# Two-layer block of recurrent, retention and attention branches with routed experts

A Trainium2 kernel in Tile, and a series of changes to it. Each change is traced through the code, then its result is given.

The kernel runs two layers, each a modulated norm, an LRU, a retention and an attention branch merged through gates, and a routed mixture of 32 experts. The weights of `Dense` pass through `raw` tiles into `whi` and `wlo` halves in `ws` slots, and the tensor engine accumulates the products in eight PSUM slots. In `moe` the experts go in pairs: `gather` and `slots` build one-hot selections, `into` and `down` apply the weights that `Experts.load` streams into a ring of tags, and `combine` adds the rows back. Tokens beyond `CAP = 64` per expert are handled by `moe_rest`, a dynamic `tc.For_i` loop over `nblk` blocks placed at the middle pair. Tracked reads and writes and the per-tag slot counts order the engines, and `tc.keep_in_program_order` pins chosen instructions.

## The inputs

The reference program's inputs, by name, type and shape:

~~~text
x: float32 [1, 256, 1024]
c: float32 [1, 1024]
ctx: float32 [1, 256, 1024]
c_ctx: float32 [1024]
w_mod: float32 [2, 1024, 6144]
b_mod: float32 [2, 6144]
norm1_g: float32 [2, 1024]
norm2_g: float32 [2, 1024]
w_in: float32 [2, 1024, 9728]
lru_conv_w: float32 [2, 4, 1024]
lru_conv_b: float32 [2, 1024]
lru_wa: float32 [2, 2, 16, 64, 64]
lru_ba: float32 [2, 2, 1024]
lru_wx: float32 [2, 2, 16, 64, 64]
lru_bx: float32 [2, 2, 1024]
lru_lambda: float32 [2, 2, 1024]
ret_lambda: float32 [2, 2, 8]
attn_sink: float32 [2, 16]
w_branch_a: float32 [2, 1024, 1024]
w_branch_b: float32 [2, 1024, 1024]
w_branch_c: float32 [2, 1024, 1024]
w_out: float32 [2, 1024, 1024]
router_group_w: float32 [2, 1024, 4]
router_group_b: float32 [2, 4]
router_expert_w: float32 [2, 1024, 32]
router_expert_b: float32 [2, 32]
expert_w_gate: float32 [2, 32, 1024, 512]
expert_w_up: float32 [2, 32, 1024, 512]
expert_w_down: float32 [2, 32, 512, 1024]
final_norm_g: float32 [1024]
~~~

## The kernel

This version passes the check below. Parts that the changes do not touch are left out, as marked.

~~~python
import collections
import math
from contextlib import ExitStack
import numpy as np
import concourse.bass as bass
import concourse.tile as tile
from concourse import mybir
from concourse._compat import with_exitstack
F32 = mybir.dt.float32
F32R = mybir.dt.float32r
I32 = mybir.dt.int32
AF = mybir.ActivationFunctionType
ALU = mybir.AluOpType
AX = mybir.AxisListType
P = 128
D = 1024
KT = D // P
SEG = 256
DEPTH = 2
EPS = 1e-6
D_IN = 9728
C_AX, C_AY, C_BQ, C_BK, C_BV, C_BG, C_CQ, C_CK, C_CV, C_GATE = (
    0, 1024, 2048, 2560, 3072, 4096, 5120, 6144, 6400, 6656)
NE = 32
DE = 512
CAP = 64
NEG = -1e30
RET_ORDER = [[[], [], [], [], ["k0", "q0", "v0", "g0", "v1", "g1", "k1", "q1", "v2", "g2", "v3", "g3"]],
             [["k0"], ["v0"], ["v1"], ["v2"], ["k1", "q0", "g0", "q1", "g1", "g2", "v3", "g3"]]]
RET_ORDER = [[[(s[0], int(s[1])) for s in part] for part in parts] for parts in RET_ORDER]
# ... lines 31 to 33 left out
    def put(name, a):
        a = np.asarray(a, f32).reshape(P, -1)
        at[name] = (sum(c.shape[1] for c in cols), a.shape[1])
        cols.append(a)
    def inv(dim):
        return (f32(10000.0) ** (-(np.arange(0, dim, 2, dtype=f32) / f32(dim)))).astype(f32)
# ... lines 40 to 70 left out
def body(ctx: ExitStack, tc: tile.TileContext, A, cst, at, out):
    nc = tc.nc
    sb = ctx.enter_context(tc.tile_pool(name="sb", bufs=1))
    psp = ctx.enter_context(tc.tile_pool(name="psp", bufs=8, space=bass.MemoryType.PSUM))
    BUFS = {"uT": 4, "yhl": 4, "y32": 2, "mg": 2, "raw": 2, "ws": 6, "dc": 1, "t4": 7, "t2": 11, "da": 1}
    SIZE = {"uT": 2048, "yhl": 2048, "y32": 2048, "mg": 2048, "raw": 2048, "ws": 1024, "dc": 2048, "t4": 1024,
            "t2": 512, "da": 640}
    cnt = [0]
    def T(tag, shape, dt=F32, name=None):
        cnt[0] += 1
        n = int(np.prod(shape[1:]))
        if tag in BUFS:
            assert n <= SIZE[tag], (tag, shape)
            return sb.tile(list(shape), dt, tag=tag, bufs=BUFS[tag], name=f"{name or tag}_{cnt[0]}",
                           padded_shape=[P, *shape[1:]] if shape[0] != P else None)
        return sb.tile(list(shape), dt, tag=tag, name=f"{name or tag}_{cnt[0]}")
    def S(shape, dt=F32, name="sm", bufs=2):
        cnt[0] += 1
        return sb.tile(list(shape), dt, tag=name, bufs=bufs, name=f"{name}_{cnt[0]}")
    def PS(shape, name="ps"):
        cnt[0] += 1
        return psp.tile(list(shape), F32, tag="ps", bufs=8, name=f"{name}_{cnt[0]}")
    act, dve, pool, pe = nc.scalar, nc.vector, nc.gpsimd, nc.tensor
    NCOL, NDR, NDA = cst.shape[1], at["cosa"][0], at["id"][0]
    cs = sb.tile([P, NCOL - NDA], F32, tag="cst", name="cst")
    nc.sync.dma_start(cs, cst[:, NDA:])
    dcs = {}
    def load_tables():
        dcs["r"] = T("dc", [P, NDR], name="dcr")
        nc.sync.dma_start(dcs["r"], cst[:, :NDR])
        dcs["a"] = T("da", [P, at["am"][0] - NDR], name="dca")
        nc.sync.dma_start(dcs["a"], cst[:, NDR:at["am"][0]])
    def load_mask():
        am = T("t2", [P, 2, P], name="am")
        nc.sync.dma_start(am, cst[:, at["am"][0]:NDA].rearrange("p (t n) -> p t n", t=2))
        dve.tensor_copy(amr, am)
# ... lines 107 to 111 left out
    amr = sb.tile([P, 2, P], F32R, tag="amr", name="amr")
    ident = C("id")
    identr = sb.tile([P, P], F32R, tag="identr", name="identr")
    dve.tensor_copy(identr, ident)
    ones = sb.tile([P, P], F32, tag="ones", name="ones")
    dve.memset(ones, 1.0)
    mhalf = sb.tile([P, 16], F32, tag="mhalf", name="mhalf")
    dve.memset(mhalf, -0.5)
    def rsqrt(dst, src, scale, n):
        pool.tensor_scalar(dst, src, scale, EPS, op0=ALU.mult, op1=ALU.add)
        pool.tensor_tensor(dst, dst, mhalf[:, :n].rearrange("p (a b) -> p a b", b=dst.shape[2])
                           if len(dst.shape) == 3 else mhalf[:, :n], op=ALU.pow)
    hd = tc.dram_tile([SEG, D], F32, name="h_dram")
    hx = tc.dram_tile([2 * SEG, D], F32, name="h_mid_dram")
    def src_rows(L, t):
        if L == 0:
            return A["ctx"][0, t * P:(t + 1) * P] if t < 2 else A["x"][0, (t - 2) * P:(t - 1) * P]
        return hd[(t - 2) * P:(t - 1) * P]
    class Dense:
        def __init__(self, seq):
            self.seq, self.at, self.raws, self.parts, self.held = seq, 0, {}, {}, 0
        def halves(self, i, kh):
            self.load(i)
            raw = self.raws[i][:, 4 * kh:4 * kh + 4]
            hi = T("ws", [P, 4, 256], F32R, name="whi")
            lo = T("ws", [P, 4, 256], F32R, name="wlo")
            ins = act.copy(hi, raw), dve.tensor_sub(lo, raw, hi.bitcast(F32))
            if i < self.held:
                for x in ins:
                    tc.keep_in_program_order(x)
            his, los = self.parts.setdefault(i, ([], []))
            his.append(hi)
            los.append(lo)
        def load(self, upto):
            for i in range(len(self.raws), min(upto + 1, len(self.seq))):
                w2d, c0 = self.seq[i]
                self.raws[i] = T("raw", [P, 8, 256])
                nc.sync.dma_start(self.raws[i], w2d[:, c0:c0 + 256].rearrange("(k p) n -> p k n", p=P))
        def split(self, upto):
            for i in range(len(self.parts), min(upto + 1, len(self.seq))):
                for kh in range(2):
                    self.halves(i, kh)
        def ahead(self):
            self.load(self.at + 1)
            self.split(self.at)
# ... lines 157 to 163 left out
        def T(self, x, n0, n1):
            xhi, xlo = x
            his, los = self.step()
            ps = [PS([P, n1 - n0], "pT") for _ in range(2)]
            for kh in range(2):
                for j in range(2):
                    for k in range(4):
                        kk = 4 * kh + k
                        wh, wl = his[kh][:, k, j * P:(j + 1) * P], los[kh][:, k, j * P:(j + 1) * P]
                        pe.matmul(ps[j], wh, xhi(kk)[:, n0:n1], start=kk == 0, stop=False)
                        pe.matmul(ps[j], wh, xlo(kk)[:, n0:n1], start=False, stop=False)
                        pe.matmul(ps[j], wl, xhi(kk)[:, n0:n1], start=False, stop=kk == 7)
                    tick()
            return ps
# ... lines 178 to 232 left out
        def br(x, nm):
            return [s for dc in range(4) for s in ((w, C_GATE + D * x + 256 * dc), (A[nm][L], 256 * dc))]
        def cq(g):
            return [(w, C_CQ + 256 * g)]
# ... lines 237 to 241 left out
    sT = sb.tile([P, 8, 32], F32, tag="sT", name="sT")
# ... lines 243 to 251 left out
    for t in range(4):
        hs[t] = T("t4", [P, D], name="h0")
        nc.sync.dma_start(hs[t], src_rows(0, t))
    def load_mod0(i, half, kq, tag):
        w = T(tag, [P, 4, 512], name="wmod")
        nc.sync.dma_start(w, A["w_mod"][0, :, i * D + 512 * half:i * D + 512 * half + 512]
                          .rearrange("(p k) n -> p k n", k=8)[:, 4 * kq:4 * kq + 4])
        return w
    def load_mod(L, i, kq, tag):
        w = T(tag, [P, 2, D], name="wmod")
        nc.sync.dma_start(w, A["w_mod"][L, :, i * D:(i + 1) * D]
                          .rearrange("(p k) n -> p k n", k=8)[:, 2 * kq:2 * kq + 2])
        return w
    def load_bias(L, i):
        bt = T("t2", [P, SEG], name="bmod")
        pool.memset(bt, 0.0)
        for m in range(2):
            src = A["b_mod"][L, i * D:(i + 1) * D]
            if L == 0 and i < 2:
                nc.sync.dma_start(bt[m::32, :].rearrange("g (h n) -> g h n", h=2),
                                  src.rearrange("(h g n) -> g h n", h=2, g=4))
            else:
                nc.sync.dma_start(bt[m::32, :], src.rearrange("(g n) -> g n", g=4))
        return bt
    wmod, bmod = {}, {}
    rows, lam_all = [T("t2", [96, P], name="rows") for _ in range(DEPTH)], T("t2", [P, 64], name="lam")
    sinkb = sb.tile([P, 32], F32, tag="sinkb", name="sinkb")
    def load_small(n):
# ... lines 280 to 283 left out
        L = 0 if n < 2 else 1
# ... lines 285 to 300 left out
    def vectors(L):
        ps = PS([P, 96])
        pe.transpose(ps, rows[L], ident[:96, :96])
        vt = sb.tile([P, 96], F32, tag=f"vec{L}", name=f"vec{L}")
# ... lines 305 to 308 left out
    sp = sb.tile([P, 64], F32, tag="sp", name="sp")
    spm = sb.tile([P, 2, 32], F32, tag="spm", name="spm")
    nsp = sb.tile([P, 32], F32, tag="nsp", name="nsp")
    def softplus():
        mx, ab, kf, r, e, w = (T("t2", [P, 64], name=f"spx{i}") for i in range(6))
        ki = T("t2", [P, 64], I32, name="spi")
        MAGIC = 12582912.0
# ... lines 316 to 339 left out
        dve.tensor_scalar(nsp, sp[:, 32:64], -1.0, None, op0=ALU.mult)
    mod_d = [[tc.dram_tile([2, D], F32, name=f"modd{L}_{i}") for i in range(6)] for L in range(DEPTH)]
    modT = [[None] * 6 for _ in range(DEPTH)]
    def mod_vec(L, i):
        ps = PS([P, SEG], "psmod")
        bt = None
        for kh in range(2):
            ws = [load_mod(L, i, 2 * kh + n, "mg") for n in range(2)]
            if kh:
                bt = load_bias(L, i)
            yield
            for k in range(4):
                for g in range(4):
                    tc.keep_in_program_order(
                        pe.matmul(ps[32 * g:32 * g + 32], sT[:, 4 * kh + k], ws[k // 2][:, k % 2, g * SEG:(g + 1) * SEG],
                                  start=kh + k == 0, stop=kh == 1 and k == 3, tile_position=(0, 32 * g)))
            yield
        mr = T("t2", [P, SEG], name="modrow")
        dve.tensor_add(mr, ps, bt)
        yield
        if i < 2:
            pt = PS([P, 2, P], "pst")
            for c in range(2):
                pe.transpose(pt[:, c], mr[:, c * P:(c + 1) * P], ident)
            mt = S([P, 2, 4, 2], name=f"modT{i}", bufs=2)
            dve.tensor_copy(mt.rearrange("p m g c -> p c g m"),
                            pt.rearrange("p c (g x) -> p c g x", g=4)[:, :, :, 0:2])
            modT[L][i] = mt.rearrange("p m g c -> p m (g c)")
        else:
            for m in range(2):
                nc.sync.dma_start(mod_d[L][i][m].rearrange("(g n) -> g n", g=4), mr[m::32, :])
        yield
    def mod_half(half):
        pss = [PS([P, P], "psmod") for _ in range(2)]
        for i in (1, 0):
            for kq in range(2):
                w = wmod.pop((i, half, kq))
                for k in range(4):
                    for g in range(4):
                        pe.matmul(pss[i][32 * g:32 * g + 32], sT[:, 4 * kq + k], w[:, k, g * P:(g + 1) * P],
                                  start=kq + k == 0, stop=kq == 1 and k == 3, tile_position=(0, 32 * g))
        for i in (1, 0):
            mr = T("t2", [P, P], name="modrow")
# ... lines 383 to 387 left out
            dve.tensor_copy(modT[0][i][:, :, 4 * half:4 * half + 4].rearrange("p m g -> p g m"),
                            pt.rearrange("p (g x) -> p g x", g=4)[:, :, 0:2])
    def bcast(dst, dram_row):
        nc.sync.dma_start(dst, bass.AP(tensor=dram_row.tensor, offset=dram_row.offset, ap=[[0, P], [1, D]]))
    soon, pend, fills, ticks, rate = collections.deque(), collections.deque(), [iter(())], [0], [1.0]
# ... lines 393 to 401 left out
    def drain():
        while soon:
            soon.popleft()()
        while pend:
            pend.popleft()()
    def staged(units, step):
        rows = collections.defaultdict(list)
        for u, stages in enumerate(units):
            for off, order, fn in stages:
                rows[u * step + off].append((order, u, fn))
        return [[f for _, _, f in sorted(rows[n], key=lambda r: r[:2])] for n in range(min(rows), max(rows) + 1)]
    def push(rows):
        for fs in rows:
            pend.append(lambda fs=fs: [f() for f in fs])
    def split(dst_hi, dst_lo, src):
        act.copy(dst_hi, src)
        dve.tensor_sub(dst_lo, src, dst_hi.bitcast(F32))
    def rope_T(ps, scale, n0, kind, name, then=None, dst=None):
        x = T("t2", [P, 512], name=name) if dst is None else dst
        act.activation(x[:, n0:], ps, AF.Copy, scale=scale)
        def rest():
            pr = PS([P, SEG], "prot")
            pe.matmul(pr, C("rot" + kind), x[:, SEG:], start=True, stop=True)
            tmp = T("t2", [P, SEG], name="rtmp")
            dve.tensor_mul(tmp, pr, C("sin" + kind))
            dve.tensor_mul(x[:, SEG:], x[:, SEG:], C("cos" + kind))
            dve.tensor_add(x[:, SEG:], x[:, SEG:], tmp)
            if then:
                then(x)
        soon.append(rest)
        return x
    def rms_scale(x, junk):
        ss = S([P, 1], name="ss", bufs=4)
        act.activation(junk, x, AF.Square, accum_out=ss)
        rs = S([P, 1], name="rs", bufs=4)
        rsqrt(rs, ss, 1.0 / D, 1)
        return rs
    def norm1(L, hs):
        xs = {}
        xt = [T("uT", [P, 2, D], name="xn") for _ in range(2)]
        rs = {}
        xs = {t: xt[t // 2][:, t % 2] for t in range(4)}
        if L:
            s4, r4 = S([P, 4, 2], name="n1s", bufs=1), S([P, 4, 1], name="n1r", bufs=1)
            for n in range(2):
                cc = slice(512 * n, 512 * n + 512)
                for t in range(4):
                    act.activation(xs[t][:, cc], hs[t][:, cc], AF.Square, accum_out=s4[:, t, n:n + 1])
            for b in range(2):
                sl = slice(2 * b, 2 * b + 2)
                dve.tensor_reduce(r4[:, sl], s4[:, sl], axis=AX.X, op=ALU.add)
                rsqrt(r4[:, sl], r4[:, sl], 1.0 / D, 2)
            for t in range(4):
                tc.keep_in_program_order(dve.tensor_scalar(xs[t], hs[t], r4[:, t], None, op0=ALU.mult))
        for t in range(0 if L else 5):
            if t < 4:
                rs[t] = rms_scale(hs[t], xs[t])
            if t:
                if t % 2:
                    act.activation(xs[t - 1], hs[t - 1], AF.Copy, scale=rs[t - 1])
                else:
                    dve.tensor_scalar(xs[t - 1], hs[t - 1], rs[t - 1], None, op0=ALU.mult)
        hi, lo = [], []
        for _ in range(2):
            hi.append(T("uT", [P, 4, 512], F32R, name="uhi"))
            lo.append(T("uT", [P, 4, 512], F32R, name="ulo"))
        us, early = {}, modT[L][0] is None
        pss = [PS([P, 4, P], "psu") for _ in range(8)]
        for t in range(4):
            for k in range(8):
                pe.transpose(pss[k][:, t], xs[t][:, k * P:(k + 1) * P], ident)
        for k in range(8):
            us[k] = pss[k]
            if early:
                if k % 2 == 0:
                    u2 = T("t4", [P, 2, 4, P], name="u")
                us[k] = u2[:, k % 2]
                (act.copy if k % 2 else dve.tensor_copy)(us[k], pss[k])
# ... lines 480 to 483 left out
        def modulate(half, n):
            if early:
                mod_half(half)
            s1, ck = modT[L][0], slice(4 * half, 4 * half + n)
            dve.scalar_tensor_tensor(a1[:, :, ck], modT[L][1][:, :, ck], 1.0, vt[:, None, ck].to_broadcast([P, 2, n]),
                                     op0=ALU.add, op1=ALU.mult)
            for k in range(4 * half, 4 * half + n):
                if L and k in (0, 4):
                    dns[L].halves(0, k // 4)
                u = us[k] if early else T("t2", [P, 4, P], name="u")
                act.activation(u[:, 0:2], us[k][:, 0:2], AF.Identity, scale=a1[:, 1, k:k + 1], bias=s1[:, 1, k:k + 1])
                dve.tensor_scalar(u[:, 2:4], us[k][:, 2:4], a1[:, 0, k:k + 1], s1[:, 0, k:k + 1],
                                  op0=ALU.mult, op1=ALU.add)
                split(hi[k // 4][:, k % 4], lo[k // 4][:, k % 4], u.rearrange("p t n -> p (t n)"))
        if L:
            dns[L].held = 2
        modulate(0, 4 if early else 8)
        if early:
            dns[0].between = lambda: modulate(1, 4)
            vectors(1)
            softplus()
        return (lambda k: hi[k // 4][:, k % 4]), (lambda k: lo[k // 4][:, k % 4])
    lru_w = {}
    def load_lru_w(L, c):
        wb = lru_w[L, c] = T("t4", [P, 2, 4, P], name="lruw")
        if L:
            tc.keep_in_program_order(dve.memset(wb, 0.0))
        else:
            pool.memset(wb, 0.0)
        for di in range(2):
            for ty, nm in enumerate(("lru_wa", "lru_wx")):
                for par in range(2):
                    nc.sync.dma_start(
                        wb[64 * par:64 * par + 64, :, 2 * di + ty, 64 * par:64 * par + 64],
                        A[nm][L, di, 4 * c + par:4 * c + 4:2].rearrange("k i j -> i k j"))
    def lru(L, dn, u, q0, between):
        vt = vec[L]
        y = [T("y32", [P, 4, 512], name="ya") for _ in range(2)]
        for c in range(4):
            lru_block(L, dn, u, q0, vt, y, c)
            between(c)
        return y
    def lru_block(L, dn, x, q0, vt, y, c):
        px, py = dn.first(x) if dn.at == 0 and q0 == 0 else (dn.T(x, 0, 512), None)
        if L and c == 0:
            load_lru_w(1, 0)
        wb = lru_w.pop((L, c))
        if c < 3:
            load_lru_w(L, c + 1)
        us = []
        for kk in range(2):
            k = 2 * c + kk
            u = T("t2", [P, 2, SEG], name="lu")
            pxv = px[kk].rearrange("p (s n) -> p s n", s=2)
            act.activation(u, pxv, AF.Identity, scale=vt[:, 8 + 16 + k:8 + 16 + k + 1], bias=vt[:, 40 + k:41 + k])
            for j in (0, 1, 3):
                s = j - 2
                a, b = max(0, -s), SEG - max(0, s)
                dve.scalar_tensor_tensor(u[:, :, a:b], pxv[:, :, a + s:b + s], vt[:, 8 + 8 * j + k:9 + 8 * j + k],
                                         u[:, :, a:b], op0=ALU.mult, op1=ALU.add)
            us.append(u.rearrange("p s n -> p (s n)"))
        st = {}
        def gates(kk, di):
            if not st:
                tags = ("yhl", "mg", "mg") if L and c % 2 else ("yhl",) * 3
                st.update((n, T(tag, [P, 4, 512], name="l" + n)) for n, tag in zip("TQG", tags))
# ... lines 550 to 575 left out
        def root():
            act.activation(st["T"], st["T"], AF.Sqrt, scale=-1.0)
# ... lines 578 to 601 left out
    def retention(L, dn, x, q0):
# ... lines 603 to 678 left out
        K, Q, V = {}, {}, {}
# ... lines 680 to 684 left out
        def queries(c):
            pq = dn.T(x, q0, 512)
            for i in range(2):
                Q[2 * c + i] = rope_T(pq[i], 1.0, q0, "r", "rq")
        def values(pr):
            V[pr] = T("t4", [P, 4, 256], name="rv")
            for b, ps in enumerate(dn.N(x, 0, 4)):
                act.copy(V[pr][:, 2 * b:2 * b + 2], ps)
# ... lines 693 to 704 left out
        def early(c):
            for op, i in RET_ORDER[L][c]:
                run[op](i)
# ... lines 708 to 714 left out
    def attention(L, dn, x, q0):
# ... lines 716 to 766 left out
        def flip(d, on_act):
            pt = PS([P, 4, P], "pat")
            for j in range(4):
                pe.transpose(pt[:, j], d["p"][:, j * P:(j + 1) * P], ident)
            d["pT"] = T("t2", [P, 4, P], name="apT")
            if on_act:
                act.copy(d["pT"], pt)
            else:
                dve.tensor_copy(d["pT"], pt)
# ... lines 776 to 797 left out
        def unit(d, g, hg, ts, more):
            units.append([(0, 0, lambda: score(d, g, hg, ts)), (1, 3, lambda: scale(d, ts)),
                          (2, 2, lambda n=len(units): flip(d, n % 2 == 0))] + more)
        for g in range(4):
            for s in range(q0 // SEG, 2):
                G = {}
                for hg in range(4):
                    ds = [{} for _ in range(1 if s == 0 else 2)]
                    def val(G=G, ds=ds, g=g, hg=hg, s=s):
                        value(G, [[ds[0]["pT"][:, 2 * i + kt] for kt in range(2)] for i in range(2)] if s == 0
                              else [[d["pT"][:, kt] for kt in range(4)] for d in ds], g, hg)
# ... lines 809 to 830 left out
        return ys, query
    def split_y(y, q0, tag="yhl"):
        res = {}
        def part(k):
# ... lines 835 to 842 left out
        return get, [[lambda k=k: part(k), lambda k=k: part(k + 1)] for k in range(0, 8, 2)]
    def gate(dn, u, q0):
        ths = []
        for p in dn.T(u, q0, 512):
# ... lines 847 to 849 left out
        return ths
    def product(x, dc, dn, y, ths, q0, mg):
        pb = dn.T(y, q0, 512)
        for j in range(2):
# ... lines 854 to 860 left out
    def by_block(v):
        return v.rearrange("p (k q) -> p q k", k=8)
    def out_proj(L, dn, mm, q0, ex):
        t0 = q0 // P
        m2 = T("mg", [P, 2, D], name="mod2")
        for m in range(2 if L == 0 else 1):
            bcast(m2[:, m], mod_d[L][2][m])
        a2 = T("mg", [P, 2, D], name="a2")
        g2 = T("t4", [P, D], name="g2")
        bcast(g2, A["norm2_g"][L])
        for m in range(2 if L == 0 else 1):
            bcast(a2[:, m], mod_d[L][4][m])
            dve.scalar_tensor_tensor(a2[:, m], a2[:, m], 1.0, g2, op0=ALU.add, op1=ALU.mult)
        hs, vs, ss = {}, {}, S([P, 4, 4], name="vss", bufs=1)
        for t in range(t0, 4):
            hs[t] = T("t4", [P, D], name="h")
            nc.sync.dma_start(hs[t], src_rows(L, t))
        if L == 0:
            v01 = T("uT", [P, 2, D], name="v01")
            vs = {t: v01[:, t] for t in range(2)}
        vs.update((t, T("t4", [P, D], name="v")) for t in (2, 3))
        for nch in range(4):
            ps = dn.N(mm, t0, 4)
            if nch < 2:
                ex.load((7 if nch else 3) if L else (5 if nch else 1))
            for b in range(t0 // 2, 2):
                for i in range(2):
                    t = 2 * b + i
                    tmp = T("t2", [P, 256], name="otmp")
                    cc = slice(256 * nch, 256 * nch + 256)
                    dve.scalar_tensor_tensor(tmp, ps[b - t0 // 2][:, i], 0.5, m2[:, 1 - b, cc], op0=ALU.mult, op1=ALU.mult)
                    dve.tensor_add(hs[t][:, cc], hs[t][:, cc], tmp)
                    q = slice(32 * nch, 32 * nch + 32)
                    dve.tensor_mul(by_block(vs[t])[:, q], hs[t][:, cc].rearrange("p (q k) -> p q k", k=8),
                                   a2[:, 1 - b, cc].rearrange("p (q k) -> p q k", k=8))
                    act.activation(tmp, hs[t][:, cc], AF.Square, accum_out=ss[:, t, nch:nch + 1])
        return hs, vs, ss
    def onehot(R, qd, NTL):
        OH = T("ws", [P, NTL, 4, CAP], F32R, name="OH")
# ... lines 900 to 902 left out
    def norm2_router(L, vs, ss, q0, ex):
        t0 = q0 // P
        NTL = 4 - t0
# ... lines 906 to 911 left out
        R = da[:, 288:288 + NTL * NE].rearrange("p (t n) -> p t n", t=NTL)
# ... lines 913 to 952 left out
        def t3(n, name, tag=None):
            return T("t2", [P, NTL, n], name=name) if tag else S([P, NTL, n], name=name, bufs=1)
# ... lines 955 to 982 left out
        M = T("t2", [P, NTL + 1, NE], name="M")
# ... lines 984 to 992 left out
        OH = onehot(R, 0, NTL)
        RT = T("t2", [NE, NTL, P], F32R, name="RT")
# ... lines 995 to 1015 left out
        W = t3(NE, "Wf", 1)
# ... lines 1017 to 1034 left out
        V = t3(NE, "V", 1)
# ... lines 1036 to 1047 left out
    class Experts:
        def __init__(self, L, slots):
            self.L, self.slots, self.tiles = L, slots, []
            order = []
# ... lines 1052 to 1059 left out
            for i in range(len(self.seq)):
                t = ring.popleft()
                self.tags.append(t.strip("*+"))
                if t[-1] != "*" and not (t[-1] == "+" and i >= 140):
                    ring.append(t)
        def load(self, n):
            for i in range(len(self.tiles), min(n, len(self.seq))):
                e, kind, kh = self.seq[i]
                src = A["expert_w_" + kind][self.L, e].rearrange("(p k) n -> p k n", p=P)
                tag, ks = self.tags[i], []
                nt = 2 if tag in ("ws", "t4") else 1
                per = src.shape[1] // 2 // nt
                for t in range(nt):
                    w = T(tag, [P, per, src.shape[2]], name="we")
                    k0 = per * (nt * kh + t)
                    nc.sync.dma_start(w, src[:, k0:k0 + per])
                    ks += [w[:, k] for k in range(per)]
                self.tiles.append(ks)
# ... lines 1078 to 1089 left out
    def moe(L, r, ex, hs):
# ... lines 1091 to 1094 left out
        def mm(*a, **k):
            keep(pe.matmul(*a, **k))
# ... lines 1097 to 1104 left out
        OHs, xTs, sels, sl, hTs, ys = {}, {}, {}, {}, {}, {}
        def select(p):
            sels[p] = T("t2", [NE, 2, CAP], F32R, name="sel")
            dve.tensor_copy(sels[p], ident[:NE, 2 * p:2 * p + 2].unsqueeze(2).to_broadcast([NE, 2, CAP]))
        def gather(qd, kh):
            if kh == 0:
                OHs[qd] = r["OH"] if qd == 0 else onehot(R, qd, NTL)
                xTs[qd] = []
            OHf = OHs[qd].rearrange("p t e s -> p t (e s)")
            xT = T("ws", [P, 4, 256], name="xT")
            xTs[qd].append(xT)
            for kp in (2 * kh, 2 * kh + 1):
                ps = PS([P, 2, 256], "pxT")
                for i in range(2):
                    k = 2 * kp + i
                    n = 0
                    for tl in range(NTL):
                        for vv in (vh, vl):
                            mm(ps[:, i], vv[tl // 2][:, tl % 2, k * P:(k + 1) * P], OHf[:, tl],
                                      start=n == 0, stop=n == 2 * NTL - 1)
                            n += 1
                (act.copy if kp % 2 else dve.tensor_copy)(xT[:, 2 * (kp % 2):2 * (kp % 2) + 2], ps)
        def slots(p):
            e0, pi, OHf = 2 * p, p % 2, OHs[p // 2].rearrange("p t e s -> p t (e s)")
            pw = PS([P, 2, 2], "pwsl")
            for tl in range(NTL):
                mm(pw.rearrange("p e i -> p (e i)"), OHf[:, tl, pi * P:(pi + 1) * P],
                          W2[:, tl, e0:e0 + 2].rearrange("p e i -> p (e i)"), start=tl == 0, stop=tl == NTL - 1)
            wsl = S([P, 1], name="wsl", bufs=2)
            for g in range(2):
                dve.tensor_reduce(wsl[64 * g:64 * g + 64], pw[64 * g:64 * g + 64, g], axis=AX.X, op=ALU.add)
            prb = PS([P, NTL * P], "prb")
            mm(prb, sels.pop(p).rearrange("e g s -> e (g s)"), RT.rearrange("e t n -> e (t n)"),
                      start=True, stop=True)
            OHT = T("t2", [P, NTL * P], F32R, name="OHT")
            dve.tensor_scalar(OHT, prb, C("ip"), None, op0=ALU.is_equal)
            sl[p] = wsl, OHT
        def into(p):
            xT, pgu = xTs[p // 2], []
            for kind in ("gate", "up"):
                wts = ex.get(2 * p, kind)
                ps = PS([P, DE], "p" + kind)
                for k in range(8):
                    if p == 0 and kind == "gate" and k == 4:
                        gather(0, 1)
                    for g in range(2):
                        o = p % 2 * P + 64 * g
                        mm(ps[64 * g:64 * g + 64], xT[k // 4][:, k % 4, o:o + 64],
                                  wts[g][k], start=k == 0, stop=k == 7, tile_position=(0, 64 * g))
                pgu.append(ps)
            if p == 0:
                slots(0)
            hTs[p] = swiglu(*pgu, sl[p][0], P)
        def flip(p):
            pt = PS([P, 4, P], "phT")
            for f in range(4):
                keep(pe.transpose(pt[:, f], hTs[p][:, f * P:(f + 1) * P], ident))
            hTs[p] = T("t2", [P, 4, P], name="hT")
            act.copy(hTs[p], pt)
        def down(p):
            wts, hT = ex.get(2 * p, "down"), hTs.pop(p)
            yh, yl = T("t4", [P, D], F32R, name="myh"), T("t4", [P, D], F32R, name="myl")
            ys[p] = yh, yl
            for half in range(2):
                cc = slice(512 * half, 512 * half + 512)
                pd = PS([P, 512], "pdn")
                for f in range(4):
                    for g in range(2):
                        mm(pd[64 * g:64 * g + 64], hT[:, f, 64 * g:64 * g + 64], wts[g][f][:, cc],
                                  start=f == 0, stop=f == 3, tile_position=(0, 64 * g))
                rows_out(yh[:, cc], yl[:, cc], pd, cc, P)
        def rows_out(yh, yl, pd, cc, n):
            y = pd
            if L:
                y = T("t2", [n, 512], name="my")
                dve.tensor_mul(y, pd, m5[0][:n, cc])
            act.copy(yh, y)
            dve.tensor_sub(yl, y, yh.bitcast(F32))
        def combine(p):
            (yh, yl), OHT = ys.pop(p), sl.pop(p)[1]
            last = p >= NP - 2 and not L
            if p == NP - 2 and not L:
                for tl in range(NTL):
                    a, h = acc[tl // 2][:, tl % 2], hs[t0 + tl]
                    dve.tensor_mul(a, a, m5[1 if t0 + tl < 2 else 0])
                    dve.tensor_add(h, h, a)
            if not acc and not L:
                acc.extend(T("mg", [P, 2, D], name="acc") for _ in range(NTL // 2))
            for half in range(2):
                cc = slice(512 * half, 512 * half + 512)
                for tl in range(NTL):
                    ps = PS([P, 512], "pcb")
                    mm(ps, OHT[:, tl * P:(tl + 1) * P], yh[:, cc], start=True, stop=False)
                    mm(ps, OHT[:, tl * P:(tl + 1) * P], yl[:, cc], start=False, stop=True)
                    if L:
                        h = hs[t0 + tl][:, cc]
                        dve.tensor_add(h, h, ps)
                        continue
                    dst = acc[tl // 2][:, tl % 2, cc]
                    if last:
                        h = hs[t0 + tl][:, cc]
                        dve.tensor_mul(dst, ps, m5[1 if t0 + tl < 2 else 0][:, cc])
                        (pool if tl < NTL // 2 else dve).tensor_add(h, h, dst)
                    elif p == 0:
                        dve.tensor_copy(dst, ps)
                    else:
                        dve.tensor_add(dst, dst, ps)
        gather(0, 0)
        select(0)
        fg = None
        for p in range(NP):
            if p == NP - 1 and L:
                fg = T("t4", [P, D], name="fg")
                bcast(fg, A["final_norm_g"])
            if p == NP - 2 and L == 0:
                m5 = [T("ws", [P, D], name="mod5") for _ in range(NTL // 2)]
                for m in range(NTL // 2):
                    bcast(m5[m], mod_d[L][5][m])
                for t in range(4):
                    hs[t] = T("t4", [P, D], name="h")
                    nc.sync.dma_start(hs[t], hx[t * P:(t + 1) * P])
            if p == NP // 2:
                down(p - 1)
                combine(p - 1)
                ex.load(12 * p + 4)
                moe_rest(L, r, [hs[t0 + tl] if L else acc[tl // 2][:, tl % 2] for tl in range(NTL)], rows_out)
                gather(p // 2, 0)
                gather(p // 2, 1)
                select(p)
                slots(p)
            if p + 1 < NP and p + 1 != NP // 2:
                select(p + 1)
            into(p)
            if p % (NP // 2):
                down(p - 1)
            flip(p)
            if p + 1 < NP and p + 1 != NP // 2:
                if p % 2:
                    gather((p + 1) // 2, 0)
                    gather((p + 1) // 2, 1)
                slots(p + 1)
            if p % (NP // 2):
                combine(p - 1)
        down(NP - 1)
        combine(NP - 1)
        return fg
    def moe_rest(L, r, dsts, rows_out):
        NTL, vh, vl, V12, w12 = r["NTL"], r["vh"], r["vl"], r["V12"], r["w12"]
        base = S([P, 1], name="base", bufs=1)
        dve.memset(base, 0.0)
        nblk = nc.values_load(r["ni"][0:1, 0:1], min_val=0, max_val=NTL * P * 2 // CAP)
        with tc.For_i(0, nblk, 1):
            ef = S([P, NE], name="ef", bufs=1)
            dve.tensor_scalar(ef, r["en"], float(CAP), base, op0=ALU.mult, op1=ALU.is_le)
            e1 = S([P, 1], name="e1f", bufs=1)
            dve.tensor_reduce(e1, ef, axis=AX.X, op=ALU.add)
            ei = S([1, 1], I32, name="ei", bufs=1)
            dve.tensor_scalar(ei, e1[0:1], float(NE - 1), None, op0=ALU.min)
            ev = nc.sync.value_load(ei[0:1, 0:1], min_val=0, max_val=NE - 1)
            vb = S([P, NTL, 2], name="vb", bufs=1)
            dve.tensor_scalar(vb, V12, base, None, op0=ALU.subtract)
# ... lines 1266 to 1270 left out
            for i in range(2):
                for tl in range(NTL):
                    pe.matmul(pw[:, 0:1], oh[i][:, tl], w12[:, tl, i:i + 1], start=i + tl == 0,
                              stop=i == 1 and tl == NTL - 1)
            wsl = S([CAP, 1], name="xwsl", bufs=1)
            dve.tensor_scalar(wsl, pw[:, 0:1], 0.5, None, op0=ALU.mult)
# ... lines 1277 to 1282 left out
            OHT = T("t2", [CAP, NTL, P], F32R, name="xOHT")
            dve.tensor_copy(OHT, pt)
            xT = T("t2", [P, 8, CAP], name="xxT")
            px = PS([P, 8, CAP], "xpx")
            for k in range(8):
                n = 0
                for tl in range(NTL):
                    for vv in (vh, vl):
                        pe.matmul(px[:, k], vv[tl // 2][:, tl % 2, k * P:(k + 1) * P], ohr[:, tl],
                                  start=n == 0, stop=n == 2 * NTL - 1)
                        n += 1
            dve.tensor_copy(xT, px)
            pgu = {}
            for kind in ("gate", "up"):
                ps = PS([CAP, DE], "xp" + kind)
                for kq in range(4):
                    w = T("ws", [P, 2, DE], name="xw")
                    nc.sync.dma_start(w, A["expert_w_" + kind][L, bass.ds(ev, 1)]
                                      .rearrange("a (p k) n -> p (a k) n", p=P)[:, 2 * kq:2 * kq + 2])
                    for k in range(2):
                        pe.matmul(ps, xT[:, 2 * kq + k], w[:, k], start=kq + k == 0, stop=kq == 3 and k == 1)
                pgu[kind] = ps
            hh = swiglu(pgu["gate"], pgu["up"], wsl, CAP)
            pt = PS([P, 4, CAP], "xphT")
            for f in range(4):
                pe.transpose(pt[:, f], hh[:CAP, f * P:(f + 1) * P], ident[:CAP, :CAP])
            hT = T("t2", [P, 4, CAP], name="xhT")
            act.copy(hT, pt)
            wd = [T("ws", [P, D], name="xwd") for _ in range(4)]
            for f in range(4):
                nc.sync.dma_start(wd[f], A["expert_w_down"][L, bass.ds(ev, 1)]
                                  .rearrange("a (p k) n -> p (a k) n", p=P)[:, f])
            yh, yl = T("t4", [CAP, D], F32R, name="xyh"), T("t4", [CAP, D], F32R, name="xyl")
            for half in range(2):
                cc = slice(512 * half, 512 * half + 512)
                ps = PS([CAP, 512], "xpd")
                for f in range(4):
                    pe.matmul(ps, hT[:, f], wd[f][:, cc], start=f == 0, stop=f == 3)
                rows_out(yh[:, cc], yl[:, cc], ps, cc, CAP)
            for tl in range(NTL):
                for half in range(2):
                    cc = slice(512 * half, 512 * half + 512)
                    ps = PS([P, 512], "xpc")
                    pe.matmul(ps, OHT[:, tl], yh[:, cc], start=True, stop=False)
                    pe.matmul(ps, OHT[:, tl], yl[:, cc], start=False, stop=True)
                    dst = dsts[tl][:, cc]
                    dve.tensor_add(dst, dst, ps)
            dve.tensor_scalar(base, base, float(CAP), None, op0=ALU.add)
    def mod_steps():
        for L, i in [(0, 2), (0, 4), (0, 3), (0, 5)] + [(1, i) for i in range(6)]:
            yield from mod_vec(L, i)
    fills[0] = mod_steps()
    for L in range(DEPTH):
        q0 = 0 if L == 0 else SEG
        dn = dns[L]
        if L == 0:
            load_lru_w(0, 0)
        u = norm1(L, hs)
        if not L:
            load_mask()
        load_tables()
        early, late = retention(L, dn, u, q0)
        ya = lru(L, dn, u, q0, early)
        ya, steps = split_y(ya, q0)
        push(steps[:3])
        yb = late(steps[3:])
        for _ in fills[0]:
            pass
        mg = [T("mg", [P, 4, 512], name="mg") for _ in range(2)]
        for dc in range(4):
            product(0, dc, dn, ya, gate(dn, u, q0), q0, mg)
        drain()
        yb, steps = split_y(yb["y"], q0)
        push(steps)
        yc, query = attention(L, dn, u, q0)
        rate[0] = 1.15 if L == 0 else 0.9
        query(0)
        query(1)
        for dc in range(4):
            product(1, dc, dn, yb, gate(dn, u, q0), q0, mg)
            if dc < 2:
                query(dc + 2)
        rate[0] = 1.0
        drain()
        yc, steps = split_y(yc["y"], q0)
        push(steps)
        mm, steps = split_y(mg, q0, ("y32", "uT"))
        for dc in range(4):
            ths = gate(dn, u, q0)
            drain()
            product(2, dc, dn, yc, ths, q0, mg)
            if dc:
                push(steps[:2] if dc == 1 else steps[dc:dc + 1])
        drain()
        if L == 0:
            ex = Experts(L, ["dc"] + ["yhl"] * 4 + ["y32"] * 2 + ["ws*", "raw", "mg*", "mg*", "raw", "t4+", "t4+"])
        else:
            ex = Experts(L, ["uT"] * 2 + ["dc"] + ["yhl"] * 4 + ["y32"] * 2 + ["ws*"] + ["raw"] * 2 + ["mg", "mg", "t4+"])
        hs, vs, ss = out_proj(L, dn, mm, q0, ex)
        r = norm2_router(L, vs, ss, q0, ex)
        fg = moe(L, r, ex, hs)
        if L == 0:
            for t in (2, 3):
                nc.sync.dma_start(src_rows(1, t), hs[t])
            dns[1].load(1)
    halves, fs = [slice(512 * n, 512 * n + 512) for n in range(2)], S([P, 2, 2], name="fss", bufs=1)
    for n, cc in enumerate(halves):
        for t in (2, 3):
            junk = T("t2", [P, 512], name="junk")
            act.activation(junk, hs[t][:, cc], AF.Square, accum_out=fs[:, t - 2, n:n + 1])
    for t in (2, 3):
        rs, rt = S([P, 1], name="ss", bufs=4), S([P, 1], name="rs", bufs=4)
        dve.tensor_reduce(rs, fs[:, t - 2], axis=AX.X, op=ALU.add)
        rsqrt(rt, rs, 1.0 / D, 1)
        for cc in halves:
            dve.scalar_tensor_tensor(hs[t][:, cc], hs[t][:, cc], rt, fg[:, cc], op0=ALU.mult, op1=ALU.mult)
            nc.sync.dma_start(out[0, (t - 2) * P:(t - 1) * P, cc], hs[t][:, cc])
_INS = ['x', 'c', 'ctx', 'c_ctx', 'w_mod', 'b_mod', 'norm1_g', 'norm2_g', 'w_in', 'lru_conv_w', 'lru_conv_b',
        'lru_wa', 'lru_ba', 'lru_wx', 'lru_bx', 'lru_lambda', 'ret_lambda', 'attn_sink', 'w_branch_a',
        'w_branch_b', 'w_branch_c', 'w_out', 'router_group_w', 'router_group_b', 'router_expert_w',
        'router_expert_b', 'expert_w_gate', 'expert_w_up', 'expert_w_down', 'final_norm_g']
def kernel(**inputs):
    import numpy as _np
# ... lines 1406 to 1411 left out
    for name in _INS:
        a = _np.ascontiguousarray(inputs[name])
        arrays[f"in_{name}_dram"] = a
        aps[name] = nc.dram_tensor(f"in_{name}_dram", a.shape, _mybir.dt.from_np(a.dtype), kind="ExternalInput").ap()
    table, at = _const_table()
    arrays["in_const_dram"] = table
    cst = nc.dram_tensor("in_const_dram", table.shape, _mybir.dt.from_np(table.dtype), kind="ExternalInput").ap()
    out = nc.dram_tensor("out_0_dram", (1, SEG, D), F32, kind="ExternalOutput").ap()
# ... lines 1420 to 1424 left out
~~~

## The check

Each version is built for the chip and then run in the instruction-level simulator with its race detector on. The run must end, and the outputs must be finite and agree with the reference within bounds. A version can fail by a data race (a PSUM bank conflict among them), a semaphore race, a deadlock, NaN or inf, wrong values, a read of memory that it has not written, or a refusal by the build. The simulator fills memory that was never written with NaN and refuses most reads of bytes that still belong to an earlier tile. Tile gives a tile its slot at its first write; tiles of one tag take their slots in the order in which the code first writes them, while other ready work may be reordered; a deadlock over slots is found when the kernel is built.

## Change 1, to the kernel above

~~~diff
--- before.py
+++ after.py
@@ -1211,7 +1211,7 @@
                         dve.tensor_add(dst, dst, ps)
         gather(0, 0)
         select(0)
-        fg = None
+        fg = nblk = None
         for p in range(NP):
             if p == NP - 1 and L:
                 fg = T("t4", [P, D], name="fg")
@@ -1225,30 +1225,28 @@
                     nc.sync.dma_start(hs[t], hx[t * P:(t + 1) * P])
             if p == NP // 2:
                 down(p - 1)
+                ex.load(12 * p + sum(t[-1] != "*" for t in ex.slots))
                 combine(p - 1)
-                ex.load(12 * p + 4)
-                moe_rest(L, r, [hs[t0 + tl] if L else acc[tl // 2][:, tl % 2] for tl in range(NTL)], rows_out)
-                gather(p // 2, 0)
                 gather(p // 2, 1)
-                select(p)
-                slots(p)
-            if p + 1 < NP and p + 1 != NP // 2:
+                moe_rest(L, r, nblk, [hs[t0 + tl] if L else acc[tl // 2][:, tl % 2] for tl in range(NTL)], rows_out)
+            if p + 1 < NP:
                 select(p + 1)
             into(p)
             if p % (NP // 2):
                 down(p - 1)
             flip(p)
-            if p + 1 < NP and p + 1 != NP // 2:
+            if p + 1 < NP:
                 if p % 2:
                     gather((p + 1) // 2, 0)
-                    gather((p + 1) // 2, 1)
+                    if p + 1 != NP // 2:
+                        gather((p + 1) // 2, 1)
                 slots(p + 1)
             if p % (NP // 2):
                 combine(p - 1)
         down(NP - 1)
         combine(NP - 1)
         return fg
-    def moe_rest(L, r, dsts, rows_out):
+    def moe_rest(L, r, nblk, dsts, rows_out):
         NTL, vh, vl, V12, w12 = r["NTL"], r["vh"], r["vl"], r["V12"], r["w12"]
         base = S([P, 1], name="base", bufs=1)
         dve.memset(base, 0.0)
@@ -1308,16 +1306,16 @@
                 pe.transpose(pt[:, f], hh[:CAP, f * P:(f + 1) * P], ident[:CAP, :CAP])
             hT = T("t2", [P, 4, CAP], name="xhT")
             act.copy(hT, pt)
-            wd = [T("ws", [P, D], name="xwd") for _ in range(4)]
-            for f in range(4):
-                nc.sync.dma_start(wd[f], A["expert_w_down"][L, bass.ds(ev, 1)]
-                                  .rearrange("a (p k) n -> p (a k) n", p=P)[:, f])
             yh, yl = T("t4", [CAP, D], F32R, name="xyh"), T("t4", [CAP, D], F32R, name="xyl")
             for half in range(2):
                 cc = slice(512 * half, 512 * half + 512)
                 ps = PS([CAP, 512], "xpd")
-                for f in range(4):
-                    pe.matmul(ps, hT[:, f], wd[f][:, cc], start=f == 0, stop=f == 3)
+                for fh in range(2):
+                    wd = T("ws", [P, 2, 512], name="xwd")
+                    nc.sync.dma_start(wd, A["expert_w_down"][L, bass.ds(ev, 1)]
+                                      .rearrange("a (p k) n -> p (a k) n", p=P)[:, 2 * fh:2 * fh + 2, cc])
+                    for f in (2 * fh, 2 * fh + 1):
+                        pe.matmul(ps, hT[:, f], wd[:, f % 2], start=f == 0, stop=f == 3)
                 rows_out(yh[:, cc], yl[:, cc], ps, cc, CAP)
             for tl in range(NTL):
                 for half in range(2):
~~~

The change issues the next quad's gather and slot set-up and a longer weight prefetch before the `moe_rest` loop, passes `nblk` in, and loads `expert_w_down` in half-column chunks. Two things are to be checked: whether the loop's `t2` and `ws` tiles all find slots beside the `OHT`, `OH` and `xT` held across it, and whether `nblk` is a loaded value when `tc.For_i` uses it.

With `NE = 32` experts in pairs, the middle pair is 8. At `p == 7` the new tail runs `gather(4, 0)`, which writes `OH` and one `xT`, and `slots(8)`. At `p == 8`, `gather(4, 1)` writes the second `xT`. Three of the six `ws` slots are then taken. `OH` is read again by `slots(9)`, and the `xT` tiles by `into(8)` and `into(9)`, all issued behind the loop.

The loop body writes eight `xw` tiles (two kinds, four `kq`) and four `xwd` tiles. It is scheduled as one unit, so the slots its tiles take must be free before it starts. Twelve tiles on a six-slot tag take all six, and three are free. The loop waits for `OH` and both `xT`; they wait for `slots(9)` and `into(9)`; those wait behind the loop. The circle closes in layer 0, whatever the `t2` count is.

`fg = nblk = None` passes `None`, but `nblk = nc.values_load(...)` still stands in `moe_rest` after `dve.memset(base, 0.0)` and rebinds the name. That place holds, yet the loop never opens.

Verdict: it deadlocks.

Result: the version deadlocked.

~~~text
DeadlockException: Deadlock detected!
Tile base_3483_18383 (needed by I-18384, InstMemset from kernel.py::1252) is waiting for a slot of tag 'base' of pool 'sb' (bufs=1); all of that tag's slots are held by base_1724_9514.
Tile dca_2099_11242 (needed by I-11243, InstDMACopy from kernel.py::102) is waiting for a slot of tag 'da' of pool 'sb' (bufs=1); all of that tag's slots are held by rt_1313_7710.
Tile xw_1739_9652 (needed by I-9530, BassTileLoopBlock from kernel.py::1254) is waiting for a slot of tag 'ws' of pool 'sb' (bufs=6); only 3 of that tag's slots are held (by OH_1676_9304, xT_1677_9306, xT_1721_9477), but this control-flow block can't start until as many are free as its body uses.
[cut]
~~~

## Change 2, to the kernel above

~~~diff
--- before.py
+++ after.py
@@ -488,15 +488,11 @@
             dve.scalar_tensor_tensor(a1[:, :, ck], modT[L][1][:, :, ck], 1.0, vt[:, None, ck].to_broadcast([P, 2, n]),
                                      op0=ALU.add, op1=ALU.mult)
             for k in range(4 * half, 4 * half + n):
-                if L and k in (0, 4):
-                    dns[L].halves(0, k // 4)
                 u = us[k] if early else T("t2", [P, 4, P], name="u")
                 act.activation(u[:, 0:2], us[k][:, 0:2], AF.Identity, scale=a1[:, 1, k:k + 1], bias=s1[:, 1, k:k + 1])
                 dve.tensor_scalar(u[:, 2:4], us[k][:, 2:4], a1[:, 0, k:k + 1], s1[:, 0, k:k + 1],
                                   op0=ALU.mult, op1=ALU.add)
                 split(hi[k // 4][:, k % 4], lo[k // 4][:, k % 4], u.rearrange("p t n -> p (t n)"))
-        if L:
-            dns[L].held = 2
         modulate(0, 4 if early else 8)
         if early:
             dns[0].between = lambda: modulate(1, 4)
@@ -506,10 +502,9 @@
     lru_w = {}
     def load_lru_w(L, c):
         wb = lru_w[L, c] = T("t4", [P, 2, 4, P], name="lruw")
-        if L:
-            tc.keep_in_program_order(dve.memset(wb, 0.0))
-        else:
-            pool.memset(wb, 0.0)
+        ms = pool.memset(wb, 0.0)
+        if L and c == 0:
+            tc.keep_in_program_order(ms)
         for di in range(2):
             for ty, nm in enumerate(("lru_wa", "lru_wx")):
                 for par in range(2):
~~~

The change drops the early `dns[L].halves` calls and the `held` setting from layer 1's `norm1`, and moves layer 1's `lruw` memset to `pool`, pinned only for block 0. Two things are to be checked: whether both halves of `parts[0]` are still produced before the first layer 1 projection reads them, and whether each `lruw` memset gets its `t4` slot without a circular wait.

`__init__` starts with an empty `parts` and `held` at 0. `split` runs over `range(len(self.parts), ...)`, so without the early calls it begins at block 0 and calls `halves(0, 0)` and `halves(0, 1)`, each filling one `hi` and one `lo`. The removed calls were guarded by `if L`, so layer 0 is untouched. `dns[1].load(1)` has put the raw weights in the two `raw` slots. With `held` at 0 the copies are unpinned, and the tracked reads and writes order them before the matmuls.

In layer 1's LRU and retention the printed lines first write `t4` tiles in the order `lruw` 0, `lruw` 1, `lruw` 2, `V[0]`, `lruw` 3, `V[1]`, `V[2]`, `V[3]`. The tag has seven slots; a later tile can take the slot of `lruw` 0, read by block 0. The older `hs` tiles are read by `norm1`, earlier in the program, so the pinned block 0 memset on `pool` stands behind everything it waits for. The later memsets wait only for work that stands earlier in the program, and the weight DMAs follow their memset by the tracked overlap.

Verdict: it passes the check.

Result: the version passed the check.

## Change 3, to the kernel above

~~~diff
--- before.py
+++ after.py
@@ -1211,8 +1211,10 @@
                         dve.tensor_add(dst, dst, ps)
         gather(0, 0)
         select(0)
-        fg = None
+        fg = nblk = None
         for p in range(NP):
+            if p == NP // 2 - 2:
+                nblk = nc.values_load(r["ni"][0:1, 0:1], min_val=0, max_val=NTL * P * 2 // CAP)
             if p == NP - 1 and L:
                 fg = T("t4", [P, D], name="fg")
                 bcast(fg, A["final_norm_g"])
@@ -1225,34 +1227,31 @@
                     nc.sync.dma_start(hs[t], hx[t * P:(t + 1) * P])
             if p == NP // 2:
                 down(p - 1)
+                ex.load(12 * p + 4)
                 combine(p - 1)
-                ex.load(12 * p + 4)
-                moe_rest(L, r, [hs[t0 + tl] if L else acc[tl // 2][:, tl % 2] for tl in range(NTL)], rows_out)
-                gather(p // 2, 0)
                 gather(p // 2, 1)
-                select(p)
-                slots(p)
-            if p + 1 < NP and p + 1 != NP // 2:
+                moe_rest(L, r, nblk, [hs[t0 + tl] if L else acc[tl // 2][:, tl % 2] for tl in range(NTL)], rows_out)
+            if p + 1 < NP:
                 select(p + 1)
             into(p)
             if p % (NP // 2):
                 down(p - 1)
             flip(p)
-            if p + 1 < NP and p + 1 != NP // 2:
+            if p + 1 < NP:
                 if p % 2:
                     gather((p + 1) // 2, 0)
-                    gather((p + 1) // 2, 1)
+                    if p + 1 != NP // 2:
+                        gather((p + 1) // 2, 1)
                 slots(p + 1)
             if p % (NP // 2):
                 combine(p - 1)
         down(NP - 1)
         combine(NP - 1)
         return fg
-    def moe_rest(L, r, dsts, rows_out):
+    def moe_rest(L, r, nblk, dsts, rows_out):
         NTL, vh, vl, V12, w12 = r["NTL"], r["vh"], r["vl"], r["V12"], r["w12"]
         base = S([P, 1], name="base", bufs=1)
         dve.memset(base, 0.0)
-        nblk = nc.values_load(r["ni"][0:1, 0:1], min_val=0, max_val=NTL * P * 2 // CAP)
         with tc.For_i(0, nblk, 1):
             ef = S([P, NE], name="ef", bufs=1)
             dve.tensor_scalar(ef, r["en"], float(CAP), base, op0=ALU.mult, op1=ALU.is_le)
@@ -1308,16 +1307,16 @@
                 pe.transpose(pt[:, f], hh[:CAP, f * P:(f + 1) * P], ident[:CAP, :CAP])
             hT = T("t2", [P, 4, CAP], name="xhT")
             act.copy(hT, pt)
-            wd = [T("ws", [P, D], name="xwd") for _ in range(4)]
-            for f in range(4):
-                nc.sync.dma_start(wd[f], A["expert_w_down"][L, bass.ds(ev, 1)]
-                                  .rearrange("a (p k) n -> p (a k) n", p=P)[:, f])
             yh, yl = T("t4", [CAP, D], F32R, name="xyh"), T("t4", [CAP, D], F32R, name="xyl")
             for half in range(2):
                 cc = slice(512 * half, 512 * half + 512)
                 ps = PS([CAP, 512], "xpd")
-                for f in range(4):
-                    pe.matmul(ps, hT[:, f], wd[f][:, cc], start=f == 0, stop=f == 3)
+                for fh in range(2):
+                    wd = T("ws", [P, 2, 512], name="xwd")
+                    nc.sync.dma_start(wd, A["expert_w_down"][L, bass.ds(ev, 1)]
+                                      .rearrange("a (p k) n -> p (a k) n", p=P)[:, 2 * fh:2 * fh + 2, cc])
+                    for f in (2 * fh, 2 * fh + 1):
+                        pe.matmul(ps, hT[:, f], wd[:, f % 2], start=f == 0, stop=f == 3)
                 rows_out(yh[:, cc], yl[:, cc], ps, cc, CAP)
             for tl in range(NTL):
                 for half in range(2):
~~~

The change reads `nblk` two pairs earlier, issues the next quad's gather and slot set-up before the `moe_rest` loop, and loads `expert_w_down` in half-column chunks. Two things are to be checked: whether the loop's `t2` and `ws` tiles, `my` and `xwd` among them, fit beside the tiles held across it, and whether `r["ni"]` is final when `nblk` is read and the value lasts until `tc.For_i`.

In layer 0 `rows_out` skips `my`, because `y = T("t2", [n, 512], name="my")` stands under `if L`, so the first loop to be met takes no `t2` tile there. In `ws`, pair 7's tail has run `gather(4, 0)`, writing `OH` and an `xT`, and pair 8 has run `gather(4, 1)`, writing another `xT`. `slots(9)`, `into(8)` and `into(9)` still have to read them, and all three calls stand behind `moe_rest`.

The loop takes eight `xw` tiles and, with two halves and two `fh`, four `xwd` tiles. As one scheduled unit it needs the slots of its tiles free at its start: twelve tiles want all six slots, and three are held. Chunking `expert_w_down` leaves four tiles there, as many as before. The loop waits for three releases, the releases wait for the readers of pairs 8 and 9, and those readers wait behind the loop. The build ends there.

`r` comes from `norm2_router` before `moe` is called, and the printed lines of `moe` and `moe_rest` only read `r["ni"]`. The value loaded at pair 6 is passed to `tc.For_i` unchanged, so that place holds.

Verdict: it deadlocks.

Result: the version deadlocked.

~~~text
DeadlockException: Deadlock detected!
Tile base_3473_18377 (needed by I-18378, InstMemset from kernel.py::1254) is waiting for a slot of tag 'base' of pool 'sb' (bufs=1); all of that tag's slots are held by base_1715_9510.
Tile dca_2099_11242 (needed by I-11243, InstDMACopy from kernel.py::102) is waiting for a slot of tag 'da' of pool 'sb' (bufs=1); all of that tag's slots are held by rt_1313_7710.
Tile xw_1730_9634 (needed by I-9512, BassTileLoopBlock from kernel.py::1255) is waiting for a slot of tag 'ws' of pool 'sb' (bufs=6); only 3 of that tag's slots are held (by OH_1676_9318, xT_1677_9320, xT_1712_9473), but this control-flow block can't start until as many are free as its body uses.
[cut]
~~~

## Change 4, to the kernel above

This one passes the check and is taken as given; later changes start from it.

~~~diff
--- before.py
+++ after.py
@@ -1173,10 +1173,10 @@
                         mm(pd[64 * g:64 * g + 64], hT[:, f, 64 * g:64 * g + 64], wts[g][f][:, cc],
                                   start=f == 0, stop=f == 3, tile_position=(0, 64 * g))
                 rows_out(yh[:, cc], yl[:, cc], pd, cc, P)
-        def rows_out(yh, yl, pd, cc, n):
+        def rows_out(yh, yl, pd, cc, n, tmp=None):
             y = pd
             if L:
-                y = T("t2", [n, 512], name="my")
+                y = T("t2", [n, 512], name="my") if tmp is None else tmp
                 dve.tensor_mul(y, pd, m5[0][:n, cc])
             act.copy(yh, y)
             dve.tensor_sub(yl, y, yh.bitcast(F32))
@@ -1211,8 +1211,10 @@
                         dve.tensor_add(dst, dst, ps)
         gather(0, 0)
         select(0)
-        fg = None
+        fg = nblk = None
         for p in range(NP):
+            if p == NP // 2 - 2:
+                nblk = nc.values_load(r["ni"][0:1, 0:1], min_val=0, max_val=NTL * P * 2 // CAP)
             if p == NP - 1 and L:
                 fg = T("t4", [P, D], name="fg")
                 bcast(fg, A["final_norm_g"])
@@ -1225,34 +1227,31 @@
                     nc.sync.dma_start(hs[t], hx[t * P:(t + 1) * P])
             if p == NP // 2:
                 down(p - 1)
+                ex.load(12 * p + sum(t[-1] != "*" for t in ex.slots))
                 combine(p - 1)
-                ex.load(12 * p + 4)
-                moe_rest(L, r, [hs[t0 + tl] if L else acc[tl // 2][:, tl % 2] for tl in range(NTL)], rows_out)
-                gather(p // 2, 0)
                 gather(p // 2, 1)
-                select(p)
-                slots(p)
-            if p + 1 < NP and p + 1 != NP // 2:
+                moe_rest(L, r, nblk, [hs[t0 + tl] if L else acc[tl // 2][:, tl % 2] for tl in range(NTL)], rows_out)
+            if p + 1 < NP:
                 select(p + 1)
             into(p)
             if p % (NP // 2):
                 down(p - 1)
             flip(p)
-            if p + 1 < NP and p + 1 != NP // 2:
+            if p + 1 < NP:
                 if p % 2:
                     gather((p + 1) // 2, 0)
-                    gather((p + 1) // 2, 1)
+                    if p + 1 != NP // 2:
+                        gather((p + 1) // 2, 1)
                 slots(p + 1)
             if p % (NP // 2):
                 combine(p - 1)
         down(NP - 1)
         combine(NP - 1)
         return fg
-    def moe_rest(L, r, dsts, rows_out):
+    def moe_rest(L, r, nblk, dsts, rows_out):
         NTL, vh, vl, V12, w12 = r["NTL"], r["vh"], r["vl"], r["V12"], r["w12"]
         base = S([P, 1], name="base", bufs=1)
         dve.memset(base, 0.0)
-        nblk = nc.values_load(r["ni"][0:1, 0:1], min_val=0, max_val=NTL * P * 2 // CAP)
         with tc.For_i(0, nblk, 1):
             ef = S([P, NE], name="ef", bufs=1)
             dve.tensor_scalar(ef, r["en"], float(CAP), base, op0=ALU.mult, op1=ALU.is_le)
@@ -1292,11 +1291,11 @@
                                   start=n == 0, stop=n == 2 * NTL - 1)
                         n += 1
             dve.tensor_copy(xT, px)
-            pgu = {}
+            pgu, ws = {}, [T("ws", [P, 2, DE], name="xw") for _ in range(2)]
             for kind in ("gate", "up"):
                 ps = PS([CAP, DE], "xp" + kind)
                 for kq in range(4):
-                    w = T("ws", [P, 2, DE], name="xw")
+                    w = ws[kq % 2]
                     nc.sync.dma_start(w, A["expert_w_" + kind][L, bass.ds(ev, 1)]
                                       .rearrange("a (p k) n -> p (a k) n", p=P)[:, 2 * kq:2 * kq + 2])
                     for k in range(2):
@@ -1308,17 +1307,17 @@
                 pe.transpose(pt[:, f], hh[:CAP, f * P:(f + 1) * P], ident[:CAP, :CAP])
             hT = T("t2", [P, 4, CAP], name="xhT")
             act.copy(hT, pt)
-            wd = [T("ws", [P, D], name="xwd") for _ in range(4)]
-            for f in range(4):
-                nc.sync.dma_start(wd[f], A["expert_w_down"][L, bass.ds(ev, 1)]
-                                  .rearrange("a (p k) n -> p (a k) n", p=P)[:, f])
             yh, yl = T("t4", [CAP, D], F32R, name="xyh"), T("t4", [CAP, D], F32R, name="xyl")
             for half in range(2):
                 cc = slice(512 * half, 512 * half + 512)
                 ps = PS([CAP, 512], "xpd")
-                for f in range(4):
-                    pe.matmul(ps, hT[:, f], wd[f][:, cc], start=f == 0, stop=f == 3)
-                rows_out(yh[:, cc], yl[:, cc], ps, cc, CAP)
+                for fh in range(2):
+                    wd = ws[fh]
+                    nc.sync.dma_start(wd, A["expert_w_down"][L, bass.ds(ev, 1)]
+                                      .rearrange("a (p k) n -> p (a k) n", p=P)[:, 2 * fh:2 * fh + 2, cc])
+                    for f in (2 * fh, 2 * fh + 1):
+                        pe.matmul(ps, hT[:, f], wd[:, f % 2], start=f == 0, stop=f == 3)
+                rows_out(yh[:, cc], yl[:, cc], ps, cc, CAP, xT.rearrange("p k c -> p (k c)")[:CAP])
             for tl in range(NTL):
                 for half in range(2):
                     cc = slice(512 * half, 512 * half + 512)
~~~

## Change 5, on top of change 4

~~~diff
--- before.py
+++ after.py
@@ -343,16 +343,14 @@
     def mod_vec(L, i):
         ps = PS([P, SEG], "psmod")
         bt = None
-        for kh in range(2):
-            ws = [load_mod(L, i, 2 * kh + n, "mg") for n in range(2)]
-            if kh:
+        for kq in range(4):
+            w = load_mod(L, i, kq, "mg")
+            for k in range(2):
+                for g in range(4):
+                    pe.matmul(ps[32 * g:32 * g + 32], sT[:, 2 * kq + k], w[:, k, g * SEG:(g + 1) * SEG],
+                              start=(kq == 0 and k == 0), stop=(kq == 3 and k == 1), tile_position=(0, 32 * g))
+            if kq == 2:
                 bt = load_bias(L, i)
-            yield
-            for k in range(4):
-                for g in range(4):
-                    tc.keep_in_program_order(
-                        pe.matmul(ps[32 * g:32 * g + 32], sT[:, 4 * kh + k], ws[k // 2][:, k % 2, g * SEG:(g + 1) * SEG],
-                                  start=kh + k == 0, stop=kh == 1 and k == 3, tile_position=(0, 32 * g)))
             yield
         mr = T("t2", [P, SEG], name="modrow")
         dve.tensor_add(mr, ps, bt)
@@ -440,24 +438,12 @@
         xs = {}
         xt = [T("uT", [P, 2, D], name="xn") for _ in range(2)]
         rs = {}
-        xs = {t: xt[t // 2][:, t % 2] for t in range(4)}
-        if L:
-            s4, r4 = S([P, 4, 2], name="n1s", bufs=1), S([P, 4, 1], name="n1r", bufs=1)
-            for n in range(2):
-                cc = slice(512 * n, 512 * n + 512)
-                for t in range(4):
-                    act.activation(xs[t][:, cc], hs[t][:, cc], AF.Square, accum_out=s4[:, t, n:n + 1])
-            for b in range(2):
-                sl = slice(2 * b, 2 * b + 2)
-                dve.tensor_reduce(r4[:, sl], s4[:, sl], axis=AX.X, op=ALU.add)
-                rsqrt(r4[:, sl], r4[:, sl], 1.0 / D, 2)
-            for t in range(4):
-                tc.keep_in_program_order(dve.tensor_scalar(xs[t], hs[t], r4[:, t], None, op0=ALU.mult))
-        for t in range(0 if L else 5):
+        for t in range(5):
             if t < 4:
+                xs[t] = xt[t // 2][:, t % 2]
                 rs[t] = rms_scale(hs[t], xs[t])
             if t:
-                if t % 2:
+                if not L and t % 2:
                     act.activation(xs[t - 1], hs[t - 1], AF.Copy, scale=rs[t - 1])
                 else:
                     dve.tensor_scalar(xs[t - 1], hs[t - 1], rs[t - 1], None, op0=ALU.mult)
@@ -488,8 +474,6 @@
             dve.scalar_tensor_tensor(a1[:, :, ck], modT[L][1][:, :, ck], 1.0, vt[:, None, ck].to_broadcast([P, 2, n]),
                                      op0=ALU.add, op1=ALU.mult)
             for k in range(4 * half, 4 * half + n):
-                if L and k in (0, 4):
-                    dns[L].halves(0, k // 4)
                 u = us[k] if early else T("t2", [P, 4, P], name="u")
                 act.activation(u[:, 0:2], us[k][:, 0:2], AF.Identity, scale=a1[:, 1, k:k + 1], bias=s1[:, 1, k:k + 1])
                 dve.tensor_scalar(u[:, 2:4], us[k][:, 2:4], a1[:, 0, k:k + 1], s1[:, 0, k:k + 1],
~~~

The change makes `mod_vec` work in four unpinned quarters, sends layer 1's `norm1` through the per-tile `rms_scale` path, and drops the early `halves` calls while keeping `held = 2`. Two things are to be checked: whether the `halves` instructions, still pinned but now issued later, get `ws` and `raw` slots without a circular wait, and whether the unpinned `psmod` matmuls accumulate in order with `mg` slots available.

With no early call, `parts` is empty when `split` first runs, so `range(len(self.parts), ...)` starts at 0 and both `kh` are made. `dns[1].load(1)` has filled the two `raw` slots. Block 0 takes four of six `ws` slots, whose older readers belong to layer 0. Block 1's first half takes the other two; its second half waits for block 0's `kh == 0` matmuls. Those need `norm1`'s `hi` and `lo` and `parts[0]`, all issued on `act` and `dve` ahead of block 1's pinned copies, so no pinned instruction blocks what it waits for. The per-row path needs four `ss` and four `rs`, and each has four buffers.

Each `psmod` quadrant gets eight matmuls over `sT[:, 2 * kq + k]`, the first with `start`. They write the same bytes, so tracking chains them. The Trainium skill's PSUM page states that `first_mm` clears only the bank's written quadrants, so the four `g` starts leave each other's sums alone. One `mg` tile per quarter rotates over two slots, and `for _ in fills[0]` exhausts the generator before layer 0's merge tiles take that tag.

Verdict: it passes the check.

Result: the version passed the check.
